# A change to a kernel

A Trainium2 kernel in raw Bass. Each change is traced through the code before it is run; then its result is given, and at the end why.

## The inputs

From the reference program:

~~~python
D_MODEL = 1024
BATCH = 1
SEQ = 1024
DEPTH = 1
GRID_W = 64
CTX_LEN = 256
D_MIX = D_MODEL
F_WIDTH = D_MIX // 4
N_FGROUPS = 4
FGROUP_DIM = F_WIDTH // N_FGROUPS
SSD_WIDTH = D_MIX - F_WIDTH
SSD_HEAD_DIM = 64
SSD_HEADS = SSD_WIDTH // SSD_HEAD_DIM
SSD_GROUPS = 4
HEADS_PER_GROUP = SSD_HEADS // SSD_GROUPS
D_STATE = 128
BC_WIDTH = SSD_GROUPS * D_STATE
CONV_DIM = SSD_WIDTH + 2 * BC_WIDTH
D_CONV = 7
CHUNK = 128
XBC_OFF = F_WIDTH + SSD_WIDTH
IN_WIDTH = XBC_OFF + CONV_DIM + 2 * SSD_HEADS
D_FF = -(-8 * D_MODEL // (3 * 256)) * 256
N_MOD = 6
EPS = 1e-6
DEPTH_2 = 2
N_MIXERS = 2
N_ATTN_LAYERS = (DEPTH_2 + 1) // 2
N_POOL_LAYERS = DEPTH_2 // 2
N_HEADS = 16
QK_NOPE_DIM = 64
QK_ROPE_DIM = 32
V_HEAD_DIM = 64
Q_LORA_RANK = 256
KV_LORA_RANK = 128
ROPE_THETA = 10000.0
Q_BLOCK = 128
POOL_WINDOWS = (2, 4, 8, 16)
N_POOL_GROUPS = 4
POOL_GROUP_DIM = D_MODEL // N_POOL_GROUPS
N_EXPERT_GROUPS = 8
EXPERTS_PER_GROUP = 8
TOP_K_IN_GROUP = 2
D_EXPERT = 256
LN_EPS = 1e-5
def setup_inputs(seed=0):
    out = dict(first_inputs(seed))
    for name, value in second_inputs(seed + 1).items():
        if name != "x":
            out[name + "_2"] = value
    return out
def setup_inputs(seed=0):
    import zlib
    import numpy as np
    out = dict(_drawn_inputs(seed))
    spreads = {}
    factors = {'ctx': 3.363,
     'b_ada': 2.746,
     'conv_b': 6.462,
     'd_skip': 7.714,
     'mla_q_norm_2': 8.0,
     'mla_kv_norm_2': 8.0,
     'pool_b_2': 3.255,
     'moe_b_grp_2': 21.82,
     'moe_b_exp_2': 24.087}
    for name, (base, spread) in spreads.items():
        noise = np.random.default_rng([zlib.crc32(name.encode()), seed]).standard_normal(out[name].shape)
        drawn = base * np.exp(spread * noise) if base else spread * noise
        out[name] = __import__('jax').numpy.asarray(drawn.astype(out[name].dtype))
    for name, factor in factors.items():
        out[name] = (out[name] * factor).astype(out[name].dtype)
    return out
~~~

## The kernel

This version passes the check below. Parts that the changes do not touch are left out, as marked.

~~~python
from contextlib import ExitStack
import numpy as np
import concourse.bass as bass
from concourse import mybir
F32 = mybir.dt.float32
F32R = mybir.dt.float32r
I32 = mybir.dt.int32
U32 = mybir.dt.uint32
BF16 = mybir.dt.bfloat16
ALU = mybir.AluOpType
ACT = mybir.ActivationFunctionType
AX = mybir.AxisListType
ds = bass.ds
P = 128
L = 1024
D = 1024
LC = 256
NT = L // P
# ... lines 19 to 22 left out
SW = 768
# ... lines 24 to 46 left out
DE = 256
# ... lines 48 to 68 left out
def constant_table():
    t = np.zeros((P, C_W), np.float32)
    i = np.arange(P)
    t[:, C_ID:C_ID + P] = np.eye(P)
# ... lines 73 to 75 left out
    t[:, C_NEG:C_NEG + P] = np.where(i[None] <= i[:, None], 0.0, NEG)
# ... lines 77 to 80 left out
    a = 2 * np.pi * np.outer(np.arange(64), np.arange(64)) / 64
    for g in range(2):
        s = slice(64 * g, 64 * g + 64)
        t[s, C_CB + 64 * g:C_CB + 64 * g + 64] = np.cos(a) / 256
        t[s, C_SB + 64 * g:C_SB + 64 * g + 64] = -np.sin(a) / 256
    t[:, C_FREQ:C_FREQ + 16] = (10000.0 ** (-np.arange(0, 32, 2, dtype=np.float32) / np.float32(32))).astype(np.float32)
    t[:, C_POOL:C_POOL + 16] = 1.0 / (np.arange(16) + 1)
    t[:, C_THR:C_THR + 8] = P * np.arange(8)
    e = np.arange(NE)
    tie = np.where(e < GROUPS, 2.0 ** 20 * (GROUPS - e), 0.0) - e
    passes = np.array(WINDOW_PASSES)[e // GROUPS]
# ... lines 92 to 96 left out
    t[:NE, C_COL + 3] = 1024 * (e % GROUPS + GROUPS * np.array(FIRST_PASS)[e // GROUPS])
    t[NE:, C_COL + 3] = 131072 * (passes - 1)
    for k in range(2):
        for m in range(NT):
# ... lines 101 to 110 stand in the diff
    for g, win in enumerate(WINS):
        back = i[None] - i[:, None]
        inside = (back >= 0) & (back < win)
        t[:, g, 0:P] = inside / win - np.eye(P)
        t[:, g, P:2 * P] = inside / np.minimum(i + 1, win)[None] - np.eye(P)
# ... lines 116 to 120 left out
def modulation(nc, K, A):
    NTT = NT + NTC
    with ExitStack() as ctx:
        def sb(n, s, d=F32):
            return ctx.enter_context(nc.sbuf_tensor("ada_" + n, s, d))
# ... lines 126 to 140 left out
        with nc.Block() as block:
            @block.sync
            def _(sp):
                sp.dma_start(K.cst[:, :], A["consts"]).then_inc(small, 16)
                at = 0
                for name, n in vecs:
                    v = A[name]
                    flat = v if len(v.shape) == 1 else v.rearrange("a n -> (a n)")
                    sp.dma_start(rows[at:at + n, :], flat.rearrange("(a p) -> a p", p=P)).then_inc(small, 16)
                    at += n
                sp.dma_start(rows[at:at + KD, :], A["ln_g_2"][0, 1].rearrange("(a p) -> a p", p=P)).then_inc(small, 16)
# ... lines 152 to 245 left out
def projection_weights(K):
    flat = K.XF[:, :, :].rearrange("p a b -> p (a b)")
    K.wz = flat[:, 0:6 * L].rearrange("p (k n) -> p k n", k=KD)
    K.wu = flat[:, 6 * L:8 * L].rearrange("p (k n) -> p k n", k=KD)
    K.late = [flat[:, 10 * L:12 * L], flat[:, 12 * L:14 * L]]
    K.z_in, K.u_in, K.dt_in, K.g_in = (K.sem("pj_" + n) for n in ("z_in", "u_in", "dt_in", "g_in"))
# ... lines 252 to 258 left out
def projections(nc, K, A):
    w_dram = A["w_in"][0].rearrange("(k p) n -> p k n", p=P)
    XF, XFc, HT, HTc, ZT = K.XF, K.XFc, K.HT, K.HTc, K.ZT
    V = XF[:, 10:14, :].rearrange("p a b -> p (a b)").rearrange("p (t n) -> p t n", n=512)
    HH, HHc, HL, HLc = K.HH, K.HHc, K.HL, K.HLc
    ps = K.ps
    wz, wu, wdt = K.wz, K.wu, K.wdt[:, :, :]
    uT = XF[:, 8:10, :]
    NCTX = 5
    with ExitStack() as ctx:
        def sb(n, s, d=F32):
            return ctx.enter_context(nc.sbuf_tensor("pj_" + n, s, d))
        with nc.sbuf_tensor("pj_zh1", [P, KD, 256], F32R) as under:
            zh1 = under
        wbuf = sb("w", [P, 2, KD, P])
        with nc.sbuf_tensor("pj_zh0", [P, KD, 512], F32R) as under:
            zh = [under, zh1]
        with nc.sbuf_tensor("pj_uh", [P, KD, 256], F32R) as under:
            uh = under
        zl = K.XL[:, 0:6 * L].rearrange("p (k n) -> p k n", k=KD)
        ul = K.XL[:, 6 * L:8 * L].rearrange("p (k n) -> p k n", k=KD)
# ... lines 280 to 285 left out
        RW = ROW + 2 * HALF
        pad = [sb(f"pad{s}", [P, L // ROW, RW]) for s in range(2)]
        padc = [sb(f"padc{s}", [P, LC + 2 * HALF]) for s in range(2)]
        acc = [sb(f"acc{s}", [P, L // ROW, ROW]) for s in range(2)]
# ... lines 290 to 295 stand in the diff
        dt_mm, dt_ev, dt_zero, dt_tr, dt_ok, z_mm, z_ev, u_mm, u_first, u_ev, v_mm, v_ev = (K.sem("pj_" + n) for n in ("dtmm", "dtev", "dtzero", "dttr", "dtok", "zmm", "zev", "umm", "ufirst", "uev", "vmm", "vev"))
        mm = [K.sem(f"pj_mm{s}") for s in range(2)]
        padded = [K.sem(f"pj_padded{s}") for s in range(2)]
        convd = [K.sem(f"pj_conv{s}") for s in range(2)]
# ... lines 300 to 307 left out
        with nc.Block() as block:
            @block.sync
            def _(sp):
# ... lines 311 to 318 left out
                for j in range(4):
                    for r in range(2):
                        at = 2048 * (r + 1) + 512 * j
                        sp.dma_start(bada[32 * j:32 * j + 1, r * 512:(r + 1) * 512], A["b_ada"][:, at:at + 512]).then_inc(b_in, 16)
# ... lines 323 to 329 left out
                for n in range(NT - 1, 2 * NT - 1):
                    store_gate(n)
                sp.wait_ge(z_mm, 2 * NT)
# ... lines 333 to 339 stand in the diff
                        sp.wait_ge(c_lo, i * 2 + (s - 1))
                        sp.dma_start(wbuf[:, s], w_dram[:, :, ds(FW + SW + i * 2 * P + s * P, P)]).then_inc(w_in[s], 16)
            @block.tensor
            def _(pe):
# ... lines 344 to 346 left out
                for k in range(KD):
# ... lines 348 to 350 left out
                    for j in range(4):
                        last = pe.matmul(ps[4][32 * j:32 * j + 24, 0:2 * P], wdt[:, k, :], HT[:, k, 2 * j * P:(2 * j + 2) * P],
                                         start=k == 0, stop=k == KD - 1)
                    last.then_inc(dt_k, 1)
                def gate_product(c, t):
                    n, (at, w) = c * NT + t, Z[c]
# ... lines 357 to 360 left out
                    for k in range(KD):
# ... lines 362 to 366 left out
                        for x, y, z in ((high, zh[c][:, k, :], 0), (high, zl[:, k, at:at + w], 1), (low, zh[c][:, k, :], 2)):
# ... lines 368 to 406 left out
                for n, (G, h, r, j, bank) in enumerate(GATES):
                    if n >= 2:
                        pe.wait_ge(l_bv, n - 1)
# ... lines 410 to 425 stand in the diff
                            for w, high, n in ((w_hi, True, 0), (w_hi, False, 1), (w_lo, True, 2)):
                                for h in range(2):
                                    x = HH[h][:, k, :] if high else HL[:, k, h * 512:(h + 1) * 512]
# ... lines 429 to 438 left out
            def _(act):
# ... lines 440 to 445 left out
                def split_weights(m):
                    act.wait_ge(w_in[m % 2], 16)
                    act.activation(w_hi[m % 2][:, :, :], wbuf[:, m % 2, :, :], ACT.Copy).then_inc(c_hi, 1)
                act.wait_ge(z_in, 32)
                for k in range(KD):
                    act.activation(HH[0][:, k, :], HT[:, k, 0:512], ACT.Copy).then_inc(h_hi, 1)
                    act.activation(zh[0][:, k, :], wz[:, k, 0:512], ACT.Copy).then_inc(g_hi, 1)
                for k in range(KD):
                    act.activation(HH[1][:, k, :], HT[:, k, 512:1024], ACT.Copy).then_inc(h_hi, 1)
                act.activation(HHc, HTc, ACT.Copy).then_inc(h_hi, 1)
                act.activation(zh[1][:, :, :], wz[:, :, 512:768], ACT.Copy).then_inc(g_hi, 1)
# ... lines 457 to 459 left out
                act.activation(uh[:, :, :], wu, ACT.Copy).then_inc(g_hi, 1)
                for n in range(NT, 2 * NT):
                    silu_gate(n)
                split_weights(0)
                for m in range(2):
                    act.wait_ge(u_mm, 2 * m + 1)
# ... lines 466 to 476 stand in the diff
                    act.wait_ge(mm[s], i + (base + 2))
                    act.wait_ge(convd[s], i + (base + 1))
                    for h in range(2):
                        last = act.activation(pad[s][:, 8 * h:8 * h + 8, HALF:HALF + ROW],
                                              ps[3 * s + h][:, :].rearrange("p (r n) -> p r n", n=ROW), ACT.Copy)
                    if with_ctx:
                        last = act.activation(padc[s][:, HALF:HALF + LC], ps[3 * s + 2][:, 0:LC], ACT.Copy)
                    last.then_inc(padded[s], 1)
                def next_weights(i, base, s):
                    act.wait_ge(w_in[s], i * 16 + (16 * base + 32))
                    act.activation(w_hi[s][:, :, :], wbuf[:, s, :, :], ACT.Copy).then_inc(c_hi, 1)
                def silu(i, base, s, with_ctx):
                    act.wait_ge(convd[s], i + (base + 2))
                    last = act.activation(XF[:, ds(i * 2 + (2 * base + s), 1), :], acc[s][:, :, :].rearrange("p (o r) n -> p o (r n)", o=1), ACT.Silu)
                    if with_ctx:
                        last = act.activation(XFc[:, ds(i * 2 + (2 * base + s), 1), :], accc[s][:, :].rearrange("p (o n) -> p o n", o=1), ACT.Silu)
# ... lines 493 to 523 left out
            def _(dve):
                def low_inputs(h, k):
# ... lines 526 to 528 left out
                    dve.tensor_tensor(HL[:, k, cols], HT[:, k, cols], HH[h][:, k, :].bitcast(F32), ALU.subtract).then_inc(h_lo, 1)
# ... lines 530 to 567 left out
                for n, (G, h, r, j, bank) in enumerate(GATES):
                    dve.wait_ge(l_br, n + 1)
                    dve.tensor_tensor(G[:, h * 512:(h + 1) * 512], ps[bank][:, :], G[:, h * 512:(h + 1) * 512], ALU.mult).then_inc(l_bv, 1)
                for m in range(2):
                    dve.wait_ge(u_first, m + 1)
# ... lines 573 to 582 stand in the diff
                def pair(i, base, with_ctx, more=True):
                    for s in range(2):
                        m = (i + base) * 2 + s
                        dve.wait_ge(padded[s], i + base + 2)
                        dve.wait_ge(silud[s], i + base + 1)
                        for tap in range(TAPS):
                            w = cw[:, ds(m, 1), tap]
                            if tap == 0:
                                last = dve.tensor_scalar(acc[s][:, :, :], pad[s][:, :, 0:ROW], w, cb[:, ds(m, 1)], ALU.mult, ALU.add)
                                if with_ctx:
                                    last = dve.tensor_scalar(accc[s][:, :], padc[s][:, 0:LC], w, cb[:, ds(m, 1)], ALU.mult, ALU.add)
                            else:
                                last = dve.scalar_tensor_tensor(out=acc[s][:, :, :], in0=pad[s][:, :, tap:tap + ROW], scalar=w,
                                                         in1=acc[s][:, :, :], op0=ALU.mult, op1=ALU.add)
                                if with_ctx:
                                    last = dve.scalar_tensor_tensor(out=accc[s][:, :], in0=padc[s][:, tap:tap + LC], scalar=w,
                                                             in1=accc[s][:, :], op0=ALU.mult, op1=ALU.add)
                            if tap == 2 and more:
                                dve.wait_ge(c_hi, i * 2 + (2 * base + s + 3))
# ... lines 602 to 609 left out
def ssd(nc, K, A):
    XF, XFc, TOK, ps, cst = K.XF, K.XFc, K.TOK, K.ps, K.cst
    Y = XF[:, 0:6, :].rearrange("p a b -> p (a b)").rearrange("p (t n) -> p t n", n=SW)
    K.Y = Y
# ... lines 614 to 623 left out
    with ExitStack() as ctx:
        def sb(n, s, d=F32):
            return ctx.enter_context(nc.sbuf_tensor("sd_" + n, s, d))
# ... lines 627 to 645 left out
        K.v_back, K.z_back = K.sem("sd_vback"), K.sem("sd_zback")
        with nc.Block() as block:
            @block.sync
            def _(sp):
                sp.dma_start(K.V, K.vrow).then_inc(K.v_back, 16)
# ... lines 651 to 855 left out
def mixer_output(nc, K, A):
    Y, ZT, V, HT, X, ps = K.Y, K.ZT, K.V, K.HT, K.X, K.ps
    ident = K.cst[:, C_ID:C_ID + P]
    wo = K.XF[:, 6:14, :]
    NJ = SW // P
    with ExitStack() as ctx:
        def sb(n, s, d=F32):
# ... lines 863 to 870 stand in the diff
        s_hi, s_lo, freed, s_first = (K.sem("mo_" + n) for n in ("shi", "slo", "freed", "sfirst"))
        GRP = 4
        junk = sb("junk", [P, D])
        st = sb("st", [P, 3, NT])
        xin = sb("xin", [P, 2, D])
        dft_in = [K.sem(f"mo_dft{s}") for s in range(NDFT)]
# ... lines 877 to 893 stand in the diff
                    sp.dma_start(xin[:, t % 2], A["x"][0, t * P:(t + 1) * P, :]).then_inc(x_in[t % 2], 16)
                    if t >= 2:
                        sp.dma_start(K.xrow[(t - 2) * P:(t - 1) * P, :], X[:, t - 2, :]).then_inc(K.x_out[t - 2], 16)
                for t in range(NT - 2, NT):
                    sp.wait_ge(addd, t + 1)
                    sp.dma_start(K.xrow[t * P:(t + 1) * P, :], X[:, t, :]).then_inc(K.x_out[t], 16)
# ... lines 900 to 912 stand in the diff
                    if g >= 4:
                        pe.wait_ge(eva if g % 2 == 0 else evv, (g - 4) // 2 + 1)
                    pe.wait_ge(nrm, 4 * half + 4)
                    for i in range(4):
                        last = pe.transpose(ps[4 + g % 4][:, i * P:(i + 1) * P], Y[:, 4 * half + i, j * P:(j + 1) * P], ident)
                    last.then_inc(tr, 1)
                pe.wait_ge(f_ev, 4)
# ... lines 920 to 945 left out
            def _(act):
                for t in range(NT):
                    act.wait_ge(gat, t + 1)
                    act.activation(junk[:, 0:SW], Y[:, t, :], ACT.Square, accum_out=st[:, 0, t:t + 1]).then_inc(sq, 1)
# ... lines 950 to 958 stand in the diff
                        act.wait_ge(mm, GRP)
                    elif n >= 4:
                        act.wait_ge(freed, n - 3 if n < 11 else n - 4)
                    if k >= 2:
                        act.wait_ge(eva if q == 0 else evv, k - 1)
                    act.activation(w_hi[n % 4], wo[:, k, :], ACT.Copy)
                    act.activation(m_hi[n % 4], HT[:, k, q * 512:(q + 1) * 512], ACT.Copy).then_inc(s_hi, 1)
# ... lines 966 to 975 left out
                for g in range(0, 2 * NJ, 2):
                    act.wait_ge(tr, g + 1)
                    act.activation(HT[:, 2 + g // 2, 0:512], ps[4 + g % 4][:, :], ACT.Identity,
                                   scale=K.cols[:, COL_GSSD + g // 2:COL_GSSD + g // 2 + 1], bias=0.0).then_inc(eva, 1)
                act.wait_ge(wo_in, 16)
# ... lines 981 to 1001 left out
            def _(dve):
# ... lines 1003 to 1012 left out
                def split(n):
# ... lines 1014 to 1020 left out
                    dve.tensor_tensor(w_lo[n % 4], wo[:, k, :], w_hi[n % 4].bitcast(F32), ALU.subtract)
                    dve.tensor_tensor(m_lo[n % 4], HT[:, k, q * 512:(q + 1) * 512], m_hi[n % 4].bitcast(F32), ALU.subtract).then_inc(s_lo, 1)
                for g in range(1, 2 * NJ, 2):
# ... lines 1024 to 1026 left out
                    dve.tensor_scalar(HT[:, 2 + g // 2, 512:1024], ps[4 + g % 4][:, :],
# ... lines 1028 to 1055 left out
                    split(n)
                for t in range(GRP, NT):
                    evict(t)
                    norm(t)
# ... lines 1060 to 1069 stand in the diff
B11, B21, B22, T2, T1, T3, T4 = range(7)
def gate_up(nc, K, A, xreg, xreg_r):
    ps, X = K.ps, K.X
    ident = K.cst[:, C_ID:C_ID + P]
    UNITS = 2 * NPAIR
    w_dram = [A[name][0].rearrange("(k p) n -> p k n", p=P) for name in ("w_gate", "w_up")]
    with ExitStack() as ctx:
        def sb(n, s, d=F32):
            return ctx.enter_context(nc.sbuf_tensor("gu_" + n, s, d))
        with nc.sbuf_tensor("gu_er", [P, 8, 512], F32R, align_bytes=LINE) as under:
# ... lines 1080 to 1082 left out
        with nc.sbuf_tensor("gu_f", [P, 4, 4, 512], F32) as under:
# ... lines 1084 to 1107 left out
        K.gu_silud = silud
# ... lines 1109 to 1128 left out
        with nc.Block() as block:
# ... lines 1130 to 1198 left out
            def _(act):
# ... lines 1200 to 1208 left out
                def split_sum(n):
                    x, at, count = ((T1, t1, 1), (T2, t2, 2), (T3, t3, 3), (T4, t4, 4))[n]
# ... lines 1211 to 1213 left out
                    act.activation(hi[x][:, :, :], at, ACT.Copy).then_inc(th, 1)
                def split(u, i):
# ... lines 1216 to 1227 left out
                    act.activation(weight(u, i, 0), source(u % 2, i), ACT.Copy).then_inc(u_hi, 1)
# ... lines 1229 to 1242 left out
                for u in range(UNITS):
                    for i in range(7):
                        if i == 0:
# ... lines 1246 to 1248 left out
                            act.activation(first[:, :], ps[4 * (u % 2)][:, :], ACT.Copy).then_inc(first_ok, 1)
# ... lines 1250 to 1255 left out
            def _(dve):
# ... lines 1257 to 1274 left out
                def low(n):
                    b, k = n // 2, 2 * (n % 2)
                    at = (full11, full21, full22)[b][:, k:k + 2, :]
                    evicted(dve, 2 * n + 1)
                    dve.tensor_tensor(lo[b][:, k:k + 2, :], at, hi[b][:, k:k + 2, :].bitcast(F32), ALU.subtract).then_inc(b_lo, 1)
                def low_sum(n):
                    x, at = ((T1, t1), (T2, t2), (T3, t3), (T4, t4))[n]
                    dve.wait_ge(th, n + 1)
                    dve.tensor_tensor(lo[x][:, :, :], at, hi[x][:, :, :].bitcast(F32), ALU.subtract).then_inc(tl, 1)
# ... lines 1284 to 1398 left out
    K.dn_raw = [xreg[:, 6 * D + s * D:6 * D + (s + 1) * D].rearrange("p (a n) -> p a n", n=512) for s in (2, 3, 0, 1)]
    K.dn_in = [K.sem(f"dn_r{s}") for s in range(NRAW)]
# ... lines 1401 to 1411 left out
def down(nc, K, A, xreg):
    ps, X = K.ps, K.X
# ... lines 1414 to 1416 left out
    with ExitStack() as ctx:
        def sb(n, s, d=F32):
            return ctx.enter_context(nc.sbuf_tensor("dn_" + n, s, d))
        ops = [sb(f"op{s}", [P, 4, 512], F32R) for s in range(NSLOT)]
        raw = K.dn_raw
        K.dn_extra = extra = sb("extra", [P, NRAW, 512])
# ... lines 1423 to 1443 left out
        with nc.Block() as block:
# ... lines 1445 to 1482 left out
            def _(act):
                def split(n):
# ... lines 1485 to 1491 left out
                    if x in (P5, P6):
                        act.activation(op[:, 0, :], weights(x, n), ACT.Copy)
                        act.activation(op[:, 1, :], raw[n % NRAW][:, 1, :], ACT.Copy).then_inc(d_hi, 1)
                    else:
                        act.activation(op[:, 0:2, :], raw[n % NRAW], ACT.Copy).then_inc(d_hi, 1)
# ... lines 1497 to 1601 left out
def first_block(nc, K, A, lasting):
    K.midrow = nc.dram_tensor("midrow", [P, 7, NPAIR, 512], F32).ap()
    with ExitStack() as ctx, ExitStack() as x_ctx, ExitStack() as h_ctx:
        def right(stack, n, s, d=F32, line=32):
            return stack.enter_context(nc.sbuf_tensor(n, s, d, side="right", align_bytes=line))
        K.x_ss = right(ctx, "x_ss", [P, NT])
        K.G1, K.G2 = right(ctx, "G1", [P, D], line=LINE), right(ctx, "G2", [P, D])
        with ExitStack() as under:
            high = right(under, "x1r", [P, 10 * D], F32R)
        half = high[:, 0:KD * 512], high[:, NT * SW:NT * SW + KD * 512]
        K.HH = [h.rearrange("p (k n) -> p k n", k=KD) for h in half]
        K.HHc = high[:, KD * 512:KD * 512 + KD * LC].rearrange("p (k n) -> p k n", k=KD)
        xreg = right(x_ctx, "x1", [P, 10 * D])
        K.XC = xreg[:, :].rearrange("p (t n) -> p t n", n=D)
        K.X = K.XC[:, 0:NT, :]
        K.ZT = xreg[:, 0:NT * SW].rearrange("p (t n) -> p t n", n=SW)
        K.V = xreg[:, NT * SW:NT * SW + NT * 512].rearrange("p (t n) -> p t n", n=512)
        with ExitStack() as under:
            low = right(under, "h1r", [P, 10 * D], F32R)
        K.HL = low[:, 0:KD * L].rearrange("p (k t) -> p k t", t=L)
        K.HLc = low[:, KD * L:KD * L + KD * LC].rearrange("p (k t) -> p k t", t=LC)
        hreg = right(h_ctx, "h1", [P, 10 * D])
        K.HT = hreg[:, 0:KD * L].rearrange("p (k t) -> p k t", t=L)
        K.HTc = hreg[:, KD * L:KD * L + KD * LC].rearrange("p (k t) -> p k t", t=LC)
        K.TOK = hreg[:, :].rearrange("p (t n) -> p t n", n=SW + 512)
        K.hraw = hreg[:, :]
        with ExitStack() as ssd_ctx:
            def sb2(n, s, d=F32):
                return ssd_ctx.enter_context(nc.sbuf_tensor(n, s, d))
            with nc.sbuf_tensor("XFr", [P, NCV, L], F32R, align_bytes=LINE) as under:
                K.XL = under[:, :, :].rearrange("p a b -> p (a b)")
            K.XF = ssd_ctx.enter_context(nc.sbuf_tensor("XF", [P, NCV, L], F32, align_bytes=LINE))
            with nc.sbuf_tensor("XFcr", [P, 10 * LC], F32R) as under:
# ... lines 1635 to 1649 left out
        K.X = lasting.enter_context(nc.sbuf_tensor("x2", [P, NT, D], F32, align_bytes=LINE))[:, :, :]
# ... lines 1651 to 1655 left out
        at, used[0] = used[0], used[0] + n
        return spare[:, at:at + n].rearrange("p (a n) -> p a n", n=shape[1])
    K.wq_hi, K.wq_lo = ([[None, None] for s in range(2)] for n in range(2))
    K.wk_hi, K.wk_lo = [None, None], [None, None]
# ... lines 1660 to 1664 left out
        K.wk_hi[s], K.wk_lo[s] = place(2, 64), place(2, 64)
    K.CKV_hi, K.CKV_lo = place(1, L)[:, 0, :], place(1, L)[:, 0, :]
    K.CQ_hi = place(2, L)
# ... lines 1668 to 1690 left out
        last = pool.tensor_tensor(lo, x[:, :, :], hi.bitcast(F32), ALU.subtract)
    return last
def latents(nc, K, A):
    X, HT, ps, cst = K.X, K.HT, K.ps, K.cst
# ... lines 1695 to 1698 left out
    with ExitStack() as ctx:
        def sb(n, s, d=F32):
            return ctx.enter_context(nc.sbuf_tensor("la_" + n, s, d))
# ... lines 1702 to 1719 left out
        with nc.Block() as block:
# ... lines 1721 to 1766 left out
            def _(act):
                for n in range(2 * NT):
                    t, h = n // 2, n % 2
                    act.wait_ge(tr0, n + 1)
                    act.activation(HT[:, 4 * h:4 * h + 4, t * P:(t + 1) * P], ps[n % 4][:, :].rearrange("p (k q) -> p k q", q=P), ACT.Copy).then_inc(ev0, 1)
# ... lines 1772 to 1774 left out
                for t in range(NT):
                    act.wait_ge(mm, t + 1)
                    act.activation(lat[:, t, :], ps[4 + t % 2][:, 0:LAT], ACT.Copy).then_inc(ev, 1)
# ... lines 1778 to 1784 left out
                for n in range(0, NS, 2):
                    act.wait_ge(tr, n + 1)
                    to, rows, col = goes[n // 2]
                    if col is None:
                        act.activation(to[rows, 0:512], ps[n % 4][rows, :], ACT.Copy).then_inc(eva, 1)
                    else:
                        act.activation(to[:, 0:512], ps[n % 4][:, :], ACT.Identity, scale=K.cols[:, col:col + 1], bias=0.0).then_inc(eva, 1)
                for n in range(2 * NT):
                    act.wait_ge(vmm, n + 1)
                    act.activation(K.VV[:, n // 2, (n % 2) * 512:(n % 2) * 512 + 512], ps[4 + n % 4][:, :], ACT.Copy).then_inc(ve, 1)
# ... lines 1795 to 1889 left out
def attention(nc, K, A):
    ps, cst = K.ps, K.cst
    ident = cst[:, C_ID:C_ID + P]
    OF = K.HT
    TURNS_ = attention_turns()
    at = {turn: n for n, turn in enumerate(TURNS_)}
    with ExitStack() as ctx:
        def sb(n, s, d=F32):
            return ctx.enter_context(nc.sbuf_tensor("at_" + n, s, d))
# ... lines 1899 to 1918 left out
        with nc.Block() as block:
            @block.sync
            def _(sp):
                for p in range(1, HEAD_PAIRS):
                    if p >= 2:
                        sp.wait_ge(item, at["q", p - 2, 1] + 1)
                    load_query_weights(sp, K, A, p, w_in[p % 2])
                sp.wait_ge(item, at["q", HEAD_PAIRS - 1, 1] + 1)
                sp.dma_start(K.WO[:, :, :], A["mla_w_o_2"][0].rearrange("(k p) n -> p k n", p=P)).then_inc(K.wo_in, 16)
            @block.gpsimd
            def _(pool):
                pool.memset(zero[:, :, :], 0.0)
                pool.drain()
                def turned_rope(p):
                    pool.wait_ge(w_in[p % 2], 80 * ((p + 1) // 2))
                    turn_query_weights(pool, K, p, zero)
                    if p >= 2:
                        pool.wait_ge(item, at["q", p - 2, 1] + 1)
# ... lines 1937 to 2126 left out
def attention_output(nc, K, A, R):
    OF, X, ps, HT = K.HT, K.X, K.ps, K.VV
    ident = K.cst[:, C_ID:C_ID + P]
    NR = 8 + NE
    with ExitStack() as ctx:
        def sb(n, s, d=F32):
            return ctx.enter_context(nc.sbuf_tensor("ao_" + n, s, d))
# ... lines 2134 to 2144 left out
        with nc.Block() as block:
# ... lines 2146 to 2164 left out
            def _(pe):
# ... lines 2166 to 2173 left out
                def logits(t):
# ... lines 2175 to 2177 left out
                    bank, at = R.place[t]
# ... lines 2179 to 2213 left out
            def _(act):
                def copy_turned(t):
                    for h in range(2):
                        act.wait_ge(turned, 2 * t + h + 1)
                        act.activation(HT[:, 4 * h:4 * h + 4, t * P:(t + 1) * P], ps[4 + h][:, :].rearrange("p (k q) -> p k q", q=P), ACT.Copy).then_inc(copied, 1)
                def split(t):
                    act.activation(OH[t % 2], OF[:, :, t * P:(t + 1) * P], ACT.Copy).then_inc(o_hi, 1)
                split(0)
                act.wait_ge(K.wo_in, 16)
                for k in range(KD):
                    act.activation(WH[:, k, :], K.WO[:, k, :], ACT.Copy).then_inc(w_hi, 1)
# ... lines 2225 to 2277 left out
def mla(nc, K, A):
    with ExitStack() as ctx:
        def sb(n, s, d=F32):
            return ctx.enter_context(nc.sbuf_tensor("mla_" + n, s, d))
        with nc.sbuf_tensor("mla_WOh", [P, KD, D], F32R, align_bytes=LINE) as under, nc.sbuf_tensor("mla_OL", [P, KD, P], F32R) as slot:
            K.WO_hi, K.OL = under, slot[:, :, :]
        with nc.sbuf_tensor("mla_CQl", [P, 2, L], F32R, align_bytes=LINE) as under:
            K.CQ_lo = under
        K.CQ = ctx.enter_context(nc.sbuf_tensor("mla_CQ", [P, 2, L], F32, align_bytes=LINE))
        K.CKV = sb("CKV", [P, L])
        K.KT = [[sb(f"KT{s}{w}", [P, L]) for w in range(2)] for s in range(2)]
        K.CS = [sb(f"CS{w}", [P, L]) for w in range(2)]
        K.VV = sb("VV", [P, NT, D])
        K.wo_in = K.sem("mla_wo_in", lasting=True)
        pairs = ExitStack()
        K.wq = [[pairs.enter_context(nc.sbuf_tensor(f"mla_wq{s}{w}", [P, 2, P], F32, side="right")) for w in range(2)] for s in range(2)]
        K.wk = [pairs.enter_context(nc.sbuf_tensor(f"mla_wk{s}", [P, 2, 64], F32, side="right")) for s in range(2)]
        with nc.sbuf_tensor("mla_WOq", [P, KD * D], F32R) as under:
            split_places(K, under)
        with nc.sbuf_tensor("mla_WKV", [P, AH, P], F32) as K.WKV:
            latents(nc, K, A)
        with nc.sbuf_tensor("mla_WOl", [P, KD, D], F32R) as under:
            K.WO_lo = under
        K.WO = sb("WO", [P, KD, D])
# ... lines 2302 to 2304 left out
        K.routing = R = routing_buffers(nc, K, "ro0_", (6, 7, 0), ((0, 4), (4, NT - 1), (NT - 1, NT)))
# ... lines 2306 to 2328 left out
    return (K.known_in[KNOWN.index(n)], 64) if n in KNOWN else (K.g_in[n % AHEAD], landed(n))
# ... lines 2330 to 2344 left out
def routing_buffers(nc, K, tag, banks, calls):
# ... lines 2346 to 2349 left out
    def sb(n, s, d=F32):
        return R.ctx.enter_context(nc.sbuf_tensor(tag + n, s, d, side="right"))
# ... lines 2352 to 2365 left out
def choose_experts(dve, K, R, a, b):
# ... lines 2367 to 2369 left out
    bank, at = R.place[a]
# ... lines 2371 to 2405 left out
def gather_rows(pool, K, q, place, sem):
    pool.indirect_dma_start(place, None, K.xrow, bass.IndirectOffsetOnAxis(ap=K.GIDX[:, q:q + 1], axis=0),
                            bounds_check=L - 1, oob_is_err=False).then_inc(sem, 16)
def routing(nc, K, A, layer, tag, R):
    ps, cst = K.ps, K.cst
    xe, r_, Ak, AS = R.xe, R.r_, R.Ak, R.AS
    F, ovc = K.F, K.ovc
    with ExitStack() as ctx:
        def sb(n, s, d=F32):
            return ctx.enter_context(nc.sbuf_tensor(tag + n, s, d))
# ... lines 2416 to 2421 left out
        one, before, code, numbers = (sb(n, [P, P], BF16) for n in ("one", "before", "code", "numbers"))
# ... lines 2423 to 2560 left out
def overflow_routing(nc, K, tag, R):
    ps, cst, F = K.ps, K.cst, K.F
    with ExitStack() as ctx:
        def sb(n, s, d=F32):
            return ctx.enter_context(nc.sbuf_tensor(tag + n, s, d))
# ... lines 2566 to 2568 left out
        base, at, ge, rwf, blf = (sb(n, [P, 2 * NT]) for n in ("base", "at", "ge", "rwf", "blf"))
# ... lines 2570 to 2646 left out
def ranked_experts(nc, K, A, layer, tag, ctx, E):
    ps, cst = K.ps, K.cst
# ... lines 2649 to 2664 left out
    def sb(n, s, d=F32):
        return ctx.enter_context(nc.sbuf_tensor(tag + n, s, d))
# ... lines 2667 to 2695 left out
    def gpsimd(pool):
# ... lines 2697 to 2701 left out
        def scatter(q):
# ... lines 2703 to 2706 left out
            pool.indirect_dma_start(K.yrow, bass.IndirectOffsetOnAxis(ap=K.SIDX[:, q:q + 1], axis=0), ysb[q % NY][:, :], None,
                                    bounds_check=2 * L - 1, oob_is_err=False).then_inc(sc[q % NY], 16)
# ... lines 2709 to 2718 left out
    def tensor(pe):
# ... lines 2720 to 2728 left out
        def first_product(x):
            pe.wait_ge(txa, end[x])
            pe.wait_ge(txv, end[x])
            for g in range(2):
# ... lines 2733 to 2736 left out
                for i in range(passes[x]):
                    if g == 0 and i == 2:
                        odd = [q for q in range(start[x]) if bank_pair(q) == (2, 3)]
                        if odd:
                            pe.wait_ge(ya, odd[-1] + 1)
                            pe.wait_ge(yv, odd[-1] + 1)
# ... lines 2743 to 2752 left out
        def turn_h(x):
# ... lines 2754 to 2757 left out
            for i in range(passes[x]):
                for k in range(2):
                    at = (i % 2) * DE + k * P
# ... lines 2761 to 2807 left out
    def scalar(act):
        def copy_x(x):
            for q in range(start[x], end[x]):
                i = q - start[x]
                act.wait_ge(tx, 2 * q + 1)
                act.activation(xT[i][:, 0:4, :].rearrange("p k r -> p (k r)"), ps[4][:, :], ACT.Copy).then_inc(txa, 1)
# ... lines 2814 to 2819 left out
        def copy_y(x):
            for q in range(start[x], end[x]):
# ... lines 2822 to 2824 left out
                act.activation(ysb[q % NY][:, 0:512], ps[bank_pair(q)[0]][:, :], ACT.Copy).then_inc(ya, 1)
# ... lines 2826 to 2864 left out
def experts(nc, K, A, layer, tag, first, count, w_in, w_base):
    ps, cst = K.ps, K.cst
# ... lines 2867 to 2874 left out
    with ExitStack() as ctx:
# ... lines 2876 to 2883 left out
        def wait(eng, sem, b, n, least=0):
# ... lines 2885 to 2894 left out
        with nc.Block() as block:
            @block.sync
            def _(sp):
# ... lines 2898 to 2900 left out
                for n in KNOWN:
                    sp.wait_ge(K.known_in[KNOWN.index(n)], 64)
                for n in sorted({n for n, j in AT_ONCE}):
                    sp.wait_ge(K.g_in[n % AHEAD], 16 * sum(1 for m, j in AT_ONCE if m == n))
# ... lines 2905 to 2917 left out
            def _(pool):
# ... lines 2919 to 2924 left out
                def gather(b, p, half):
# ... lines 2926 to 2929 left out
                    pool.indirect_dma_start(xg[p], None, K.xrow, bass.IndirectOffsetOnAxis(ap=sgi[p][:, :], axis=0),
                                            bounds_check=L - 1, oob_is_err=False).then_inc(ga[p], 16)
                def scatter(b, p, half):
                    if not isinstance(b, int) or b >= 2:
                        pool.wait_ge(sc[p], half * 16)
# ... lines 2935 to 2939 left out
                    pool.indirect_dma_start(K.yrow, bass.IndirectOffsetOnAxis(ap=ssi[p][:, :], axis=0), ysb[p], None,
                                            bounds_check=2 * L - 1, oob_is_err=False).then_inc(sc[p], 16)
# ... lines 2942 to 2953 left out
            def _(pe):
                def turn_x(b, p, half):
                    pe.wait_ge(ga[p], half * 16 + 16)
# ... lines 2957 to 2961 left out
                def first_product(b, s, quarter):
                    pe.wait_ge(w_in[s], quarter * 16 + w_base + 16)
# ... lines 2964 to 3049 left out
def moe(nc, K, A, layer, R, after):
    with ExitStack() as ctx:
        def sb(n, s, d=F32):
            return ctx.enter_context(nc.sbuf_tensor(f"moe{layer}_" + n, s, d, align_bytes=LINE))
        sb("room", [P, IN_RING, PIECE], F32)
        flat = K.weights[:, :, :].rearrange("p s n -> p (s n)")
        K.place = ring_places(K)
        K.g_in, K.known_in = [K.sem(f"moe{layer}_g{s}") for s in range(AHEAD)], K.known[layer]
        K.last_in = [K.sem(f"moe{layer}_last{k}") for k in range(2)]
        chosen = ExitStack()
        K.F = chosen.enter_context(nc.sbuf_tensor(f"moe{layer}_F", [P, 5, 2 * NT], F32))
        K.ovc = chosen.enter_context(nc.sbuf_tensor(f"moe{layer}_ovc", [NE, 1], F32))
# ... lines 3062 to 3064 left out
        K.WE = [w.rearrange("p (g n) -> p g n", n=PIECE) for w in raw]
        K.W13 = [w[:, 0:KD * 2 * DE].rearrange("p (k j n) -> p k j n", k=KD, j=2) for w in raw]
        K.W2 = [w[:, KD * 2 * DE:].rearrange("p (k n) -> p k n", k=2) for w in raw]
# ... lines 3068 to 3072 left out
        for i in range(AT_TOP):
            with nc.sbuf_tensor(f"moe{layer}_top{i}", [P, PIECE], F32, side="right") as under:
# ... lines 3075 to 3101 left out
def between_experts(nc, K, A, R, ctx, E):
    ps = K.ps
# ... lines 3104 to 3107 left out
    def sb(n, s, d=F32):
        return ctx.enter_context(nc.sbuf_tensor("be_" + n, s, d))
# ... lines 3110 to 3175 left out
    def vector(dve):
# ... lines 3177 to 3209 left out
        def add(t):
            dve.wait_ge(mixed, t + 1)
            for h in range(2):
                half = X[:, t, h * 512:(h + 1) * 512]
# ... lines 3214 to 3247 left out
        for first, last in R.calls:
# ... lines 3249 to 3307 left out
    def tensor(pe):
        def pooling(t):
# ... lines 3310 to 3314 left out
            for k in range(KD):
                g, cols = k // 2, slice(k * P, (k + 1) * P)
                at = ps[k // 4][:, (k % 4) * P:(k % 4 + 1) * P]
# ... lines 3318 to 3343 left out
        def logits(t):
# ... lines 3345 to 3347 left out
            bank, at = R.place[t]
# ... lines 3349 to 3363 left out
def final_norm(nc, K, A, ctx, E):
    X, ps = K.X, K.ps
    def sb(n, s, d=F32):
        return ctx.enter_context(nc.sbuf_tensor("fn_" + n, s, d))
# ... lines 3368 to 3468 left out
        act.activation(factor_on, ident, ACT.Copy, scale=ALPHA).then_inc(formed, 1)
# ... lines 3470 to 3482 left out
def second_block(nc, K, A, lasting):
    K.yrow = nc.dram_tensor("yrow", [2 * L, D], F32).ap()
    K.clear()
    with nc.sbuf_tensor("hregr", [P, 9 * D], F32R, align_bytes=LINE) as under:
        K.spare_rows = under[:, 8 * D:].rearrange("p (k q) -> p k q", q=P)
    K.hreg = lasting.enter_context(nc.sbuf_tensor("hreg", [P, 9 * D], F32, align_bytes=LINE))[:, :]
    K.HT = K.hreg[:, 0:KD * L].rearrange("p (k t) -> p k t", t=L)
    with ExitStack() as ctx:
        def sb(n, s, d=F32):
            return ctx.enter_context(nc.sbuf_tensor(n, s, d))
        K.GT = sb("GT", [P, 2, NT])
        K.EO, K.ORD = sb("EO", [1, OVER + 1], I32), sb("ORD", [1, NE], I32)
        K.SIDX, K.GIDX = sb("SIDX", [P, NB], I32), sb("GIDX", [P, NB], I32)
        with nc.sbuf_tensor("moe_ring", [P, IN_RING, PIECE], F32, align_bytes=LINE) as under:
            K.weights = under
        K.place = ring_places(K)
        K.known = [[K.sem(f"moe{layer}_known{g}", lasting=True) for g in range(len(KNOWN))] for layer in range(2)]
# ... lines 3500 to 3512 left out
    def sem(name, lasting=False):
        s = nc.alloc_semaphore(name=name)
        if not lasting:
            held.append(s)
        return s
# ... lines 3518 to 3522 left out
def build(nc, A):
    with ExitStack() as ctx:
        def sb(n, s, d=F32):
            return ctx.enter_context(nc.sbuf_tensor(n, s, d))
        K = Memory()
        K.sem, K.clear = semaphore_pool(nc)
        K.psum = ctx.enter_context(nc.psum_tensor("psum", [P, 8, 512], F32))
        K.ps = [K.psum[:, i, :] for i in range(8)]
        K.cst = sb("cst", [P, C_W])
        K.cols = sb("cols", [P, NCOL])
        K.A1, K.B1, K.A2, K.B2 = (sb(n, [P, KD]) for n in ("A1", "B1", "A2", "B2"))
        K.xrow = nc.dram_tensor("xrow", [L, D], F32).ap()
        K.zrow, K.vrow = nc.dram_tensor("zrow", [P, NT, SW], F32).ap(), nc.dram_tensor("vrow", [P, NT, 512], F32).ap()
# ... lines 3536 to 3551 left out
    arrays, A = {}, {}
# ... lines 3553 to 3557 left out
        A[name] = nc.dram_tensor(f"in_{name}", a.shape, mybir.dt.from_np(a.dtype), kind="ExternalInput").ap()
# ... lines 3559 to 3563 left out
~~~

## The check

Each version is built for the chip and then run in the instruction-level simulator with its race detector on. The run must end, and the outputs must be finite and agree with the reference within bounds. A version can fail by a data race, a semaphore race, a deadlock, NaN or inf, wrong values, a read of memory that it has not written, or a refusal by the build. The simulator fills memory that was never written with NaN and refuses most reads of bytes that still belong to an earlier tile.

## Change 1, to the kernel above

~~~diff
--- before.py
+++ after.py
@@ -101,10 +101,12 @@
             t[:, C_VAL + 2 * (k * NT + m)] = 2 * i + k + 1
             t[:, C_VAL + 2 * (k * NT + m) + 1] = 256 * m
     return t
+CLASSES = (0, 2, 1, 3)
 def dft_table():
-    n = np.arange(L // 2)
-    a = [2 * np.pi * (np.outer(n, 2 * n + odd) % L) / L for odd in range(2)]
-    return np.stack([np.stack([np.cos(x), np.sin(x)], 1) for x in a]).astype(np.float32)
+    n = np.arange(L // 4)
+    a = [2 * np.pi * (np.outer(n, 4 * n + r) % L) / L for r in CLASSES]
+    t = np.stack([np.stack([np.cos(x), np.sin(x)], 1) for x in a])
+    return t.reshape(4, 2, P, 2, L // 4).transpose(0, 2, 1, 3, 4).astype(np.float32)
 def band_table():
     i = np.arange(P)
     t = np.zeros((P, len(WINS), 2 * P + 16), np.float32)
@@ -290,6 +292,8 @@
         with nc.sbuf_tensor("pj_dT", [P, 3 * P], F32) as turned:
             dT = turned[:, :]
         accc = [sb(f"accc{s}", [P, LC]) for s in range(2)]
+        V_TILES, V_JOINED = (0, 1, 2, 3, 4, 6, 5, 7), (5, 7)
+        quarter, v_join = [accc[m][:, :] for m in range(2)], K.sem("pj_vjoin")
         gate = [pad[s][:, :, :].rearrange("p r n -> p (r n)") for s in range(2)]
         z_in, u_in, s_in = K.z_in, K.u_in, K.sem("pj_s_in")
         w_in = [K.sem(f"pj_w{s}") for s in range(2)]
@@ -333,7 +337,8 @@
                 for s in range(2):
                     sp.dma_start(wbuf[:, s], w_dram[:, :, FW + SW + s * P:FW + SW + (s + 1) * P]).then_inc(w_in[s], 16)
                 store_gate(2 * NT - 1)
-                sp.wait_ge(v_ev, NT)
+                sp.wait_ge(v_ev, NT - len(V_JOINED))
+                sp.wait_ge(v_join, len(V_JOINED))
                 sp.dma_start(K.vrow, V).then_inc(v_out, 16)
                 with sp.Fori(1, NCV // 2) as i:
                     for s in range(2):
@@ -410,16 +415,22 @@
                     pe.matmul(ps[bank][:, :], one[32 * j:32 * j + 1, :], mod[32 * j:32 * j + 1, (r - 1) * 512:r * 512],
                               start=True, stop=True).then_inc(l_br, 1)
                 pe.wait_ge(u_ev, 2)
-                for t in range(NT):
-                    if t >= 2:
-                        pe.wait_ge(v_ev, t - 1)
+                for n, t in enumerate(V_TILES):
+                    if n >= 2:
+                        if n - 2 in V_JOINED:
+                            pe.wait_ge(v_join, V_JOINED.index(n - 2) + 1)
+                        else:
+                            pe.wait_ge(v_ev, sum(1 for x in range(n - 1) if x not in V_JOINED))
                     for m in range(2):
-                        last = pe.matmul(ps[4 + t % 2][:, m * 256:(m + 1) * 256], uT[:, m, t * P:(t + 1) * P],
+                        at = quarter[m][:, (t - 2) * P:(t - 1) * P] if t in (2, 3) else uT[:, m, t * P:(t + 1) * P]
+                        last = pe.matmul(ps[4 + n % 2][:, m * 256:(m + 1) * 256], at,
                                          K.cst[:, C_CB:C_CB + 256], start=True, stop=True)
                     last.then_inc(v_mm, 1)
                 pe.wait_ge(h_lo, 2 * KD + 1)
                 def pair(i, base, with_ctx):
                     for s in range(2):
+                        if s == 1 and base == 0:
+                            pe.wait_ge(v_join, len(V_JOINED))
                         pe.wait_ge(c_lo, i * 2 + (2 * base + s + 1))
                         pe.wait_ge(padded[s], i + base + 1)
                         for k in range(KD):
@@ -466,11 +477,13 @@
                     act.activation(uT[:, m, 0:512], ps[2 * m][:, :], ACT.Copy).then_inc(u_first, 1)
                     if m == 0:
                         split_weights(1)
-                for t in range(NT):
-                    act.wait_ge(v_mm, t + 1)
-                    act.activation(V[:, t, :], ps[4 + t % 2][:, :], ACT.Copy).then_inc(v_ev, 1)
+                for n, t in enumerate(V_TILES):
+                    if n in V_JOINED:
+                        continue
+                    act.wait_ge(v_mm, n + 1)
+                    act.activation(V[:, t, :], ps[4 + n % 2][:, :], ACT.Copy).then_inc(v_ev, 1)
                 act.wait_ge(zero, 2)
-                act.wait_ge(v_ev, NT)
+                act.wait_ge(v_ev, NT - len(V_JOINED))
                 for s in range(2):
                     act.sem_inc(padded[s], 1)
                 def padded_rows(i, base, s, with_ctx):
@@ -573,10 +586,27 @@
                     dve.wait_ge(u_mm, 2 * m + 2)
                     dve.tensor_tensor(uT[:, m, 512:1024], uT[:, m, 0:512], ps[2 * m + 1][:, :], ALU.subtract)
                     dve.drain()
-                    dve.tensor_tensor(uT[:, m, 0:512], uT[:, m, 0:512], ps[2 * m + 1][:, :], ALU.add).then_inc(u_ev, 1)
+                    dve.tensor_tensor(uT[:, m, 0:512], uT[:, m, 0:512], ps[2 * m + 1][:, :], ALU.add)
+                    dve.drain()
+                    dve.tensor_tensor(quarter[m], uT[:, m, 0:256], uT[:, m, 256:512], ALU.subtract)
+                    dve.drain()
+                    dve.tensor_tensor(uT[:, m, 0:256], uT[:, m, 0:256], uT[:, m, 256:512], ALU.add).then_inc(u_ev, 1)
                 for m in range(2):
                     dve.wait_ge(c_hi, m + 1)
                     dve.tensor_tensor(w_lo[m][:, :, :], wbuf[:, m, :, :], w_hi[m][:, :, :].bitcast(F32), ALU.subtract).then_inc(c_lo, 1)
+                for i, n in enumerate(V_JOINED):
+                    def parts(x):
+                        y = x.rearrange("p (m c f) -> p c m f", m=2, c=2)
+                        return y[:, 0], y[:, 1]
+                    (one_c, one_s), (three_c, three_s) = parts(V[:, 4 + i, :]), parts(V[:, 6 + i, :])
+                    other_c, other_s = parts(ps[4 + n % 2][:, :])
+                    dve.wait_ge(v_ev, 5 + i)
+                    dve.wait_ge(v_mm, n + 1)
+                    dve.tensor_tensor(three_c, one_c, other_s, ALU.subtract)
+                    dve.tensor_tensor(three_s, one_s, other_c, ALU.add)
+                    dve.drain()
+                    dve.tensor_tensor(one_c, one_c, other_s, ALU.add)
+                    dve.tensor_tensor(one_s, one_s, other_c, ALU.subtract).then_inc(v_join, 1)
                 for s in range(2):
                     dve.sem_inc(convd[s], 1)
                     dve.sem_inc(silud[s], 1)
@@ -863,8 +893,8 @@
             return ctx.enter_context(nc.sbuf_tensor("mo_" + n, s, d))
         with ExitStack() as under:
             w_hi = [under.enter_context(nc.sbuf_tensor(f"mo_whi{i}", [P, D], F32R))[:, :] for i in range(4)]
-        NDFT = 4
-        dft = sb("dft", [P, NDFT, 2, L // 2])
+        NDFT = len(CLASSES)
+        dft = sb("dft", [P, NDFT, 2, 2, L // 4])
         w_lo = K.spare[0]
         m_hi = K.spare[1][0:4]
         m_lo = K.spare[1][4:] + [sb(f"mlo{i}", [P, 512], F32R)[:, :] for i in range(3)]
@@ -877,17 +907,13 @@
         x_in = [K.sem(f"mo_x{s}") for s in range(2)]
         (wo_in, four, gat, sq, sqd, rt, inv, nrm, tr, eva, evv, f_ev, mm, cpy, sq2, var2, rt2, fin, addd) = (K.sem("mo_" + n) for n in (
             "woin", "four", "gat", "sq", "sqd", "rt", "inv", "nrm", "tr", "eva", "evv", "fev", "mm", "cpy", "sq2", "var2", "rt2", "fin", "addd"))
-        dft_dram = A["dft"].rearrange("e (t p) c k -> (e t) p (c k)", p=P)
         K.x_out = [K.sem(f"mo_xout{t}") for t in range(NT)]
         with nc.Block() as block:
             @block.sync
             def _(sp):
-                for n in range(NT):
-                    if n >= NDFT:
-                        sp.wait_ge(four, n - NDFT + 1)
-                    sp.dma_start(dft[:, n % NDFT], dft_dram[n]).then_inc(dft_in[n % NDFT], 16)
-                    if n == NDFT - 1:
-                        sp.dma_start(wo, A["w_out"][0].rearrange("(k p) n -> p k n", p=P)).then_inc(wo_in, 16)
+                for n in range(NDFT):
+                    sp.dma_start(dft[:, n], A["dft"][n]).then_inc(dft_in[n], 16)
+                sp.dma_start(wo, A["w_out"][0].rearrange("(k p) n -> p k n", p=P)).then_inc(wo_in, 16)
                 for t in range(NT):
                     if t >= 2:
                         sp.wait_ge(addd, t - 1)
@@ -900,13 +926,15 @@
             @block.tensor
             def _(pe):
                 pe.wait_ge(K.v_back, 16)
-                for n in range(NT):
-                    odd, t = n // 4, n % 4
-                    pe.wait_ge(dft_in[n % NDFT], 16 * (n // NDFT + 1))
+                for n, r in enumerate(CLASSES):
+                    odd, half = r % 2, r // 2
+                    pe.wait_ge(dft_in[n], 16)
                     for m in range(2):
-                        for c in range(2):
-                            last = pe.matmul(ps[2 * m + odd][:, :], V[:, n, m * 256 + c * P:m * 256 + (c + 1) * P],
-                                             dft[:, n % NDFT, c, :], start=t == 0 and c == 0, stop=t == 3 and c == 1)
+                        for t in range(2):
+                            for c in range(2):
+                                last = pe.matmul(ps[2 * m + odd][:, half * 256:(half + 1) * 256],
+                                                 V[:, 2 * n + t, m * 256 + c * P:m * 256 + (c + 1) * P],
+                                                 dft[:, n, t, c, :], start=t == 0 and c == 0, stop=t == 1 and c == 1)
                     last.then_inc(four, 1)
                 for g in range(2 * NJ):
                     j, half = g // 2, g % 2
@@ -950,9 +978,11 @@
                     act.drain()
                 act.wait_ge(sqd, 1)
                 act.activation(st[:, 1, :], st[:, 0, :], ACT.Sqrt).then_inc(rt, 1)
-                act.wait_ge(four, NT)
-                for n in range(4):
-                    act.activation(HT[:, n // 2, n % 2:L:2], ps[n][:, :], ACT.Copy).then_inc(f_ev, 1)
+                for odd in range(2):
+                    act.wait_ge(four, 2 * odd + 2)
+                    for m in range(2):
+                        act.activation(HT[:, m, :].rearrange("p (j h o) -> p o h j", h=2, o=2)[:, odd],
+                                       ps[2 * m + odd][:, :].rearrange("p (h j) -> p h j", h=2), ACT.Copy).then_inc(f_ev, 1)
                 def split(n):
                     q, k = n // KD, n % KD
                     if n == 11:
@@ -1060,10 +1090,10 @@
             @block.gpsimd
             def _(pool):
                 pool.wait_ge(wo_in, 16)
-                pool.wait_ge(four, NT)
+                pool.wait_ge(four, len(CLASSES))
                 for n in range(2):
                     pool.tensor_copy(w_hi[n], wo[:, n, :])
-                    pool.wait_ge(f_ev, 2 * n + 2)
+                    pool.wait_ge(f_ev, n + 3)
                     pool.tensor_copy(m_hi[n], HT[:, n, 0:512]).then_inc(s_first, 1)
 NPAIR = KF // 2
 A11, A12, S4, S2, S1, S3, A22 = range(7)
~~~

### Trace

Step 1, the hunks in order.
- `dft_table`: four residue classes (0,2,1,3), each 256 by 256, laid out as (class, p, t, c, k).
- Projections setup: `V_TILES`, `V_JOINED`, `quarter` as an alias of `accc[0..1]`, new semaphore `v_join`.
- SP: the `K.vrow` store waits on v_ev 6 and v_join 2.
- PE: V loop reordered; tiles 2 and 3 read `quarter`; banks 4 and 5; a new wait in `pair`.
- ACT: skips n=5 and n=7; self-wait becomes 6.
- DVE: `quarter` and a second fold of `uT`; join products into V tiles 4 to 7.
- Mixer: `dft` reshaped; 4 loads; PE writes half banks of ps[0..3]; ACT evicts in a new order; Pool waits on four 4 and f_ev n+3.

Step 2, the table. `a` holds outer(n, 4j+r), 256 by 256. The stack gives (4,256,2,256), the reshape (4,2,128,2,256), the transpose (4,128,2,2,256). `A["dft"][n]` is [128,2,2,256], the shape of `dft[:, n]`. Row t*128+p lands at partition p, slot t. `dft` stays 4*2*2*256 = 4096 floats per partition, equal to 4*2*512, so the overlaid w_hi (4*1024 floats) still lies under it.
`astype` may keep the transposed memory order of the array. Only the line that hands arrays over could mind that, and it is left out; the shape and values are right.

Step 3, the algebra. After the first fold, uT[0:512] is the sum s and uT[512:1024] the difference d. Frequencies 4j need s[n]+s[n+256], and 4j+2 need s[n]-s[n+256]; `quarter` holds the latter.
For odd k, X = sum of w^(nk) (d[n] + w^(256k) d[n+256]), with factor -i for k=4j+1 and +i for 4j+3. V holds Z = c + i s, its sine table being negative. One minus i times other is (one_c + other_s, one_s - other_c); one plus i times other is (one_c - other_s, one_s + other_c). The four `tensor_tensor` lines compute exactly these, and `three_*` is formed before `one_*` is overwritten. Signs agree.

Step 4, tile positions. n=0..7 gives t=0,1,2,3,4,6,5,7. n=5 is t=6, joined with V[:,4] into V[:,4] and V[:,6]; n=7 is t=7, joined with V[:,5] into V[:,5] and V[:,7]. For t=2, `quarter[m]` columns (t-2)*P are 0:128; for t=3, 128:256. The mixer reads `V[:, 2 * n + t`: class 0 takes tiles 0,1; class 2 takes 2,3; class 1 takes 4,5; class 3 takes 6,7. This matches CLASSES.

Step 5, bank reuse and counts in the V loop. n=2 waits v_ev 1, n=3 waits 2, n=4 waits 3, n=5 waits 4, n=6 waits 5 (x=0..4), n=7 waits v_join 1. Each is the reader of n-2 in the same bank. DVE i=0 waits v_ev 5 (V[:,4] stored) and v_mm 6; i=1 waits v_ev 6 (V[:,5], from n=6) and v_mm 8. `other` is bank 4+n%2 = 5 in both cases, while ACT reads bank 4.
Can it lock? ACT needs only v_mm in its V loop. PE n=7 needs join 0, which needs n=4 and n=5. Join 1 needs n=6 and n=7. DVE reaches the joins after c_hi 2, which ACT gives through `split_weights(1)` before its V loop. No cycle.

Step 6, who guards the banks in `pair`? s=0 uses banks 0 to 2. Banks 0 and 2 were read by ACT before its V loop, and bank 1 by DVE before u_ev. s=1 uses 3, 4 and 5. Bank 3 was read by DVE before u_ev; bank 4's last reader is ACT n=6, covered by `padded` after v_ev 6; bank 5's last reader is DVE, covered by the new v_join 2. The wait is conditioned on base==0; c_lo at `i * 2 + (2 * base + s + 1)` and padded at `i + base + 1` make the first turn i=0, base=0. The call itself is left out. Inside a loop the wait would be harmless, since the count stays at 2.

Step 7, the early write of `accc`. `pj_dT` (384 floats) was released just before `accc`, so it overlies accc[0] and half of accc[1]. Could dT still be in use when DVE writes `quarter`? DVE first passes `dve.wait_ge(l_br, n + 1)` for every gate. Those increments sit on PE matmuls after all the left-out PE lines up to 406, and the Trainium skill's TensorE page says matmuls complete in program order. So PE reads of dT there are over. ACT's earlier work is behind `u_first`. The earlier `zh0` overlay spans 16384 bytes, while pads, padc and acc alone take 8960+2096+8192 = 19248, so accc lies beyond it.
The other direction: PE reads `quarter` at n=2 and n=3, and DVE itself waits v_mm 6 before any convolution writes accc. Closed.

Step 8, same-engine hazards on DVE. The Trainium skill's VectorE page warns that a read after a write without synchronisation can be stale. Each dependent pair here has `dve.drain()` between: after the sum, after `quarter`, and before `one_*` is overwritten. The last add carries u_ev, so PE's wait on u_ev 2 covers both m. Operands: PSUM appears as one input only, output is in SBUF, and all views start at partition 0. V and uT are separate rows of XF (10:14 against 8:10).

Step 9, the store of V. SP waits v_ev 6 and v_join 2. The join's increment sits on DVE's last write, behind the other three writes in its FIFO; V[:,0..3] come from ACT under v_ev. All 8 tiles are written: 0 to 5 by ACT, 4 to 7 by DVE.

Step 10, mixer PE. For n=0, r=0: bank 2m, half 0. n=1, r=2: bank 2m, half 1. n=2, r=1: bank 2m+1, half 0. n=3, r=3: bank 2m+1, half 1. Does the second start damage the first half? The PSUM page says a first matmul clears bits over the whole bank but not data; half 0's group is complete by then, so nothing is left to add. Four counts reach 1 to 4, after m=1 each time.

Step 11, eviction. ACT waits four 2 for even banks 0 and 2, then four 4 for banks 1 and 3; PE is writing only odd banks meanwhile. Output index j*4 + h*2 + o equals 4j + r with r = 2*half + odd. Both sides are [P,2,256]. f_ev order is m0 even, m1 even, m0 odd, m1 odd, so Pool's f_ev 3 means HT[:,0] whole and 4 means HT[:,1] whole. Pool writes w_hi over dft only after four 4; ACT passes four 4 too. PE's f_ev 4 is unchanged.

Step 12, removed waits. SP's `four` waits protected dft slot reuse, which no longer happens: 4 slots, 4 loads, each dft_in at 16. The xin loads are now earlier, into their own buffer; X stores still wait on addd. A wait on `four` of 8 in left-out DVE lines would hang; every printed one was altered.

Step 13, weighing. Nothing printed fails. The riskiest new access is DVE writing `quarter` over dT's bytes, closed by the l_br waits. Remaining doubt lies in left-out waits and the array order of the table. The forecast is that the version passes.

Verdict before the run: it passes the check (chance of passing: 88 in 100).

### Result

The version passed the check. It also gave the right result on a Trainium2 chip.

## Why change 1 passed

A near version failed with a data race:

~~~text
PsumBankConflict: PSUM bank conflict (core 0): PE WRITE(psum) and the earlier DVE READ(psum) both use PSUM bank 5, partitions 0-31, and nothing orders them: the earlier instruction is DVE instruction #98 and engine PE is only synchronized with DVE instructions through #94.
Prior Instruction I-1866 : DVE TensorTensor out=[dt.float32@XF_set+12928:[[14336, 128], [256, 2], [1, 128]]] in=[dt.float32@XF_set+12928:[[14336, 128], [256, 2], [1, 128]], dt.float32@psum_set+2560:[[4096, 128], [256, 2], [1, 128]]] op=AluOpType.subtract  update:S[pj_vjoin]++1
[cut]
~~~

From that version to this one:

~~~diff
--- before.py
+++ after.py
@@ -430,4 +430,6 @@
                 def pair(i, base, with_ctx):
                     for s in range(2):
+                        if s == 1 and base == 0:
+                            pe.wait_ge(v_join, len(V_JOINED))
                         pe.wait_ge(c_lo, i * 2 + (2 * base + s + 1))
                         pe.wait_ge(padded[s], i + base + 1)
~~~

The easiest place to break was PSUM bank 5, where the reader of a V product moved from ACT to DVE. Both joined products, n=5 and n=7, go to `ps[4 + n % 2]`, bank 5, and `pair` uses bank 5 for s=1. ACT stores only six tiles, so `padded` now follows `v_ev` 6 and says nothing of DVE's joins. `c_lo` does not help either: DVE raises it before the joins.

What holds the order is `pe.wait_ge(v_join, len(V_JOINED))` under `if s == 1 and base == 0:`. The near version lacks exactly these two lines.

Its message names a PE write against DVE's read in bank 5. The read at psum+2560 is 5*512, and the output XF+12928 is 10240+5*512+128, the sine part of `V[:, 5, :]`. That is the last product of the second join, instruction #98, which carries the second `pj_vjoin` increment. PE was synchronized only through #94, likely the first join's increment, which PE awaits before n=7.

The deciding rule comes from the message and from the PSUM page of the Trainium skill: accesses by two engines to one bank and quadrant need a semaphore order. The near version on a chip: not run.

The trace in hindsight. Step 6 decided it: it found that DVE is "bank 5's last reader" and that `v_join` 2 guards it, which the near run confirms. Step 13 ranked `quarter` over dT's bytes as the riskiest access, while the near run shows the bank 5 handover failing; step 6 had already closed that one.

Step 7 rests partly on left-out uses of dT, step 12 on left-out waits on `four`, step 2 on the left-out line that hands the table over, and step 6 on the left-out call of `pair`. The passing run settles these doubts for the simulator. The right result on the chip also settles the table's array order and the values there.

To carry over. When the evacuation of a PSUM bank moves to another engine, check that the next writer of that bank waits for that engine's last read. A semaphore raised by the former reader without having waited for that read, or by the new one before its read, does not order it.
